# A change to a kernel

A Trainium2 kernel in raw Bass. Each change is traced through the code before it is run; then its result is given, and at the end why.

## The inputs

From the reference program:

~~~python
D_MODEL = 1024
BATCH = 1
SEQ = 256
DEPTH = 2
HEAD_DIM = 64
D_MIX = D_MODEL
POOL_WIDTH = D_MIX // 4
POOL_WINDOWS = (2, 4, 8, 16)
POOL_GROUP = POOL_WIDTH // len(POOL_WINDOWS)
MOBA_WIDTH = D_MIX // 4
MOBA_HEADS = MOBA_WIDTH // HEAD_DIM
MOBA_BLOCK = 256
MOBA_TOPK = 3
MOBA_QCHUNK = 32
DIL_WIDTH = D_MIX // 4
DIL_HEADS = DIL_WIDTH // HEAD_DIM
DILATIONS = ((128, 1), (512, 4), (2048, 16))
CONV_WIDTH = D_MIX - POOL_WIDTH - MOBA_WIDTH - DIL_WIDTH
CONV_KERNEL = 31
ROPE_THETA = 500000.0
ROPE_DIMS = HEAD_DIM // 4
D_FF = 2816
RMS_EPS = 1e-6
LN_EPS = 1e-5
NEG_INF = -1e30
OFF_POOL = 0
OFF_MOBA = OFF_POOL + POOL_WIDTH
OFF_DIL = OFF_MOBA + 3 * MOBA_WIDTH
OFF_CONV = OFF_DIL + 3 * DIL_WIDTH
D_IN = OFF_CONV + 2 * CONV_WIDTH
GRID_W = 64
CTX_LEN = 256
EPS = 1e-6
NEG_INF_2 = -1e30
MIX_WIDTH = D_MODEL
A_GROUPS = 4
A_CHUNK = 128
A_WIDTH = MIX_WIDTH // 2
A_GDIM = A_WIDTH // A_GROUPS
B_HEADS = 8
B_WIDTH = MIX_WIDTH - A_WIDTH
B_HDIM = B_WIDTH // B_HEADS
def setup_inputs(seed=0):
    out = dict(first_inputs(seed))
    for name, value in second_inputs(seed + 1).items():
        if name != "x":
            out[name + "_2"] = value
    return out
def setup_inputs(seed=0):
    import zlib
    import numpy as np
    out = dict(_drawn_inputs(seed))
    spreads = {}
    factors = {'conv_b': 6.396,
     'conv_ln_b': 8.0,
     'a_b_s_2': 3.235,
     'a_v_g_2': 5.624,
     'b_rpb_2': 6.343,
     'c_q_g_2': 8.0,
     'c_k_g_2': 8.0,
     'conv_b_2': 5.417}
    for name, (base, spread) in spreads.items():
        noise = np.random.default_rng([zlib.crc32(name.encode()), seed]).standard_normal(out[name].shape)
        drawn = base * np.exp(spread * noise) if base else spread * noise
        out[name] = __import__('jax').numpy.asarray(drawn.astype(out[name].dtype))
    for name, factor in factors.items():
        out[name] = (out[name] * factor).astype(out[name].dtype)
    return out
~~~

## The kernel

This version passes the check below. Parts that the changes do not touch are left out, as marked.

~~~python
from contextlib import ExitStack
import numpy as np
import concourse.bass as bass
from concourse import mybir
F = mybir.dt.float32
R = mybir.dt.float32r
I32 = mybir.dt.int32
ACT = mybir.ActivationFunctionType
ALU = mybir.AluOpType
AX = mybir.AxisListType.X
MUL, ADD, SUB = ALU.mult, ALU.add, ALU.subtract
DEPTH = 2
# ... lines 13 to 22 left out
    at, out = 0, {}
# ... lines 24 to 28 left out
    def __init__(self, sem, step):
        self.sem, self.step, self.count, self.at, self.known = sem, step, 0, {}, False
    def tick(self, key):
        self.count += self.step
        self.also(key)
        return self.sem, self.step
    def also(self, key):
        if not self.known:
            self.at[key] = self.count
# ... lines 38 to 70 left out
def program(nc, a, out):
    with ExitStack() as ctx:
        def sb(name, shape, dt=F):
            return ctx.enter_context(nc.sbuf_tensor("s_" + name, shape, dt))
# ... lines 75 to 77 left out
        X = sb("X", [128, 2, 8, 256])
        xh = sb("xh", [128, 8, 512], R)
        xl = sb("xl", [128, 8, 512], R)
        big = sb("big", [128, 11264])
        hh = sb("hh", [128, 2, 512], R)
        hl = sb("hl", [128, 2, 512], R)
        tmp = sb("tmp", [128, 6, 512])
        aux = sb("aux", [128, 2, 512])
# ... lines 86 to 93 left out
        st = sb("st", [128, 8, 16])
# ... lines 95 to 99 left out
        ps = [ctx.enter_context(nc.psum_tensor(f"ps{i}", [128, 512], F)) for i in range(8)]
        signals = []
        def signal(name, step=1):
            signals.append(Signal(ctx.enter_context(nc.semaphore("s_" + name)), step))
            return signals[-1]
        x_in, vec_in, ca_in, pos_in = (signal(n, 16) for n in ("x_in", "vec_in", "ca_in", "pos_in"))
# ... lines 106 to 112 stand in the diff
        half, shifted, y_out, table = (signal(n) for n in ("half", "shifted", "y_out", "table"))
        w_low, x_low, summed, scaled = (signal(n) for n in ("w_low", "x_low", "summed", "scaled"))
        normed, hidden, resid, tapped = (signal(n) for n in ("normed", "hidden", "resid", "tapped"))
        roped, masked, row_max, divided = (signal(n) for n in ("roped", "masked", "row_max", "divided"))
        modulated, angle, centred, mixed = (signal(n) for n in ("modulated", "angle", "centred", "mixed"))
        biased, cleared = (signal(n) for n in ("biased", "cleared"))
        def const(name):
            i, n = ca_at[name]
            return ca[:, i:i + n]
# ... lines 122 to 132 left out
        def pair(ap):
            return ap.rearrange("p (a t) -> p a t", t=256)
        def both(t):
            return t.unsqueeze(1).to_broadcast([128, 2, 256])
        def T(i):
            return tmp[:, i, :]
# ... lines 139 to 142 left out
        order = weight_order()
        unit = {nj: u for u, nj in enumerate(order)}
# ... lines 145 to 174 left out
        before = {("mix", 0): ("ffn1", 0), ("ffn2", 0): ("mix", 0), ("ffn1", 1): ("ffn2", 0), ("mix", 1): ("ffn1", 1),
                  ("ffn2", 1): ("mix", 1), ("final", 0, 0): ("ffn2", 1)}
# ... lines 177 to 182 left out
        qk = {n: big[:, 1084 + 512 * i:1596 + 512 * i] for i, n in enumerate(("qd", "kd", "qm", "km"))}
        vs = {n: big[:, 3132 + 512 * i:3644 + 512 * i].rearrange("p (a f) -> p a f", f=256)
              for i, n in enumerate(("vd", "vm"))}
        U = big[:, 9728:10272].rearrange("p (c t) -> p c t", t=272)
        W1 = big[:, 10272:10816].rearrange("p (c t) -> p c t", t=272)
        W2 = aux[:, :, :].rearrange("p a t -> p (a t)")[:, 0:544].rearrange("p (c t) -> p c t", t=272)
        cos1, sin1 = ropes[:, 0, :], ropes[:, 1, :]
        Qe = big[:, 0:2048].rearrange("p (c t) -> p c t", t=512)
        Ke = big[:, 2048:4096].rearrange("p (c t) -> p c t", t=512)
# ... lines 192 to 197 stand in the diff
        k_places = [big[:, 10240:10752], big[:, 10752:11264], cb[:, 768:1280], cb[:, 1280:1792]]
        fill_bank = {}
        mixer_bank = {x: 6 - n % 2 for n, x in enumerate(
            [("in", 7), ("in", 8), ("in", 0), ("in", 4), ("in", 5), ("rope", "qd"), ("in", 6), ("rope", "kd"), ("fill", 0),
             ("fill", 1), ("in", 1), ("in", 2), ("rope", "qm"), ("in", 3), ("rope", "km"), ("fill", 2), "pool",
             ("fill", 3), ("fill", 4), ("fill", 5), ("fill", 6), "mean", ("fill", 7), "stat", "rs", ("fill", 8)] + [("out", j) for j in range(4)])}
# ... lines 204 to 214 left out
        class Heads:
            def __init__(self, name, heads, E, PT, out_at, sbank, tbank, obank):
                self.name, self.heads, self.E, self.PT, self.out_at = name, heads, E, PT, out_at
                self.sbank, self.tbank, self.obank = sbank, tbank, obank
            def pair_of(self, p):
                return [(2 * p + i, self.heads[2 * p + i]) for i in range(2)]
            def e(self, h, q, W):
                return self.E[h % len(self.E)](q, 0, W)
            def pt(self, h):
                return self.PT[h % 2].rearrange("p (c t) -> p c t", t=256)
            def banks2(self, h):
                return self.heads[h]["W"][1] == 512
            def bank(self, h, q):
                return self.sbank[2 * q + h % 2] if self.banks2(h) else self.sbank[h % 2]
            def score(self, h, q):
                W, off = self.heads[h]["W"][q], 0 if self.banks2(h) else 256 * q
                return ps[self.bank(h, q)][:, off:off + W]
        def mixer_heads(l):
            heads = []
            for kind in "dm":
                for h in range(4):
                    rb, c = 64 * (h % 2), h // 2
                    mk = pair(one("dilated" if kind == "d" else "causal"))
                    heads.append({
# ... lines 239 to 243 left out
                        "k": lambda W, K=qk["k" + kind], rb=rb, c=c: K[rb:rb + 64, 256 * c:256 * c + W],
                        "v": lambda kc, kind=kind, h=h: vs["v" + kind][:, kc, 64 * h:64 * h + 64],
                        "qk_in": [roped[("mix", l), "q" + kind], roped[("mix", l), "k" + kind]],
                        "v_in": [copied[("mix", l), "v" + kind]]})
            return Heads(
                ("mix", l), heads,
# ... lines 250 to 279 stand in the diff
            heads = []
# ... lines 281 to 296 stand in the diff
            def load(*which):
                for name, j in which:
                    u = unit[name, j]
                    if u >= SLOTS:
                        sp.wait_ge(*w_low[u - SLOTS])
                    sp.dma_start(raw[:, u % SLOTS, :], a[name][j]).then_inc(*raw_in[u % SLOTS].tick(u))
            sp.dma_start(X[:, 1, :, :], a["x"]).then_inc(*x_in.tick(0))
            load(*order[0:1])
            sp.dma_start(ca[:, :], a["c_all"]).then_inc(*ca_in.tick(0))
            load(*order[1:3])
            sp.dma_start(ropes[:, 0, :].bitcast(I32), a["pos"]).then_inc(*pos_in.tick(0))
            load(*order[3:4])
            for f in range(2):
                sp.dma_start(ada_buf(f), a["w_ada"][f]).then_inc(*ada_in[f].tick(f))
            load(*order[4:10])
            sp.dma_start(cb[:, 0:c1_n], a["c_one"]).then_inc(*cb_in.tick("one"))
            second = unit["ffn2_gate", 12] + 3
            load(*order[10:second])
            sp.wait_ge(*product[("mix", 1), "out", 3])
            sp.dma_start(cb[:, 0:c2_n], a["c_two"]).then_inc(*cb_in.tick("two"))
# ... lines 317 to 331 stand in the diff
        def tensor(pe):
            freed = {}
            def claim(b):
                if b in freed:
                    pe.wait_ge(*freed[b])
            def mm(o, lhsT, rhs, start, stop):
                return pe.matmul(o, lhsT, rhs, start=start, stop=stop, skip_group_check=True)
# ... lines 339 to 346 left out
            def chunks(u, banks, keys, N, x_waits=None, k_major=False, lo=0, aside={}, at=None, last=True):
# ... lines 348 to 354 left out
                for n, (k, c) in enumerate(steps):
# ... lines 356 to 361 left out
                    off = (256 * c if one_bank else 0) if at is None else at[0]
# ... lines 363 to 368 left out
            def tokens(u, banks, keys, tiles, x_waits=None, together=False, aside={}, last=True, source=None):
# ... lines 370 to 375 left out
                for n, (k, i) in enumerate(steps):
# ... lines 377 to 385 left out
                    W, L = w_cols(u, k, 0, 256)
# ... lines 387 to 417 left out
            def stat(key, t, b, ready):
                pe.wait_ge(*ready)
                claim(b)
                for t_ in range(2):
                    for h in range(2):
                        at = 256 * h + 128 * t_
                        m = mm(ps[b][:, 2 * t_:2 * t_ + 2], T(t)[:, at:at + 128], const("mean1024")[:, 0:2],
                               t_ + h == 0, True)
                m.then_inc(*product.tick((key, "stat")))
                freed[b] = rooted[key]
# ... lines 428 to 543 left out
            def scores(H, p):
                for q in range(2):
                    for h, hd in H.pair_of(p):
                        if H.banks2(h) or q == 0:
                            claim(H.bank(h, q))
                        for w in hd["qk_in"]:
                            pe.wait_ge(*w)
                        mm(H.score(h, q), hd["q"](q), hd["k"](hd["W"][q]), True, True).then_inc(
                            *product.tick((H.name, "s", h, q)))
                        freed[H.bank(h, q)] = (masked if hd["mask"] else exped)[H.name, h, q if H.banks2(h) else 1]
            def turns(H, p):
                for h, hd in H.pair_of(p):
                    for q in range(2):
                        b = H.tbank[q]
                        claim(b)
                        pe.wait_ge(*divided[H.name, h, q])
                        e = H.e(h, q, hd["W"][q])
                        for kc in range(hd["W"][q] // 128):
                            m = pe.transpose(ps[b][:, 128 * kc:128 * kc + 128], e[:, 128 * kc:128 * kc + 128],
                                             const("ident"))
                        m.then_inc(*product.tick((H.name, "t", h, q)))
                        freed[b] = turned[H.name, h, q]
            def values(H, p):
                b = H.obank[p % len(H.obank)]
                claim(b)
                (h0, hd0), (h1, hd1) = H.pair_of(p)
                pe.wait_ge(*turned[H.name, h1, 1])
                for w in hd1["v_in"]:
                    pe.wait_ge(*w)
                nkc = hd0["W"][1] // 128
                for kc in range(nkc):
                    for h, hd in H.pair_of(p):
                        lo = 128 if hd["W"][0] <= 128 * kc else 0
                        r = 64 * (h % 2)
# ... lines 578 to 583 stand in the diff
                g = [0]
                def bank():
                    g[0] += 1
                    return 5 + g[0] % 2
                def project(j, after, x_waits=None, aside={}):
                    b = bank()
                    chunks(unit["w_in", 9 * l + j], [b], [(s, "in", j)], 256, x_waits, x_waits is not None, aside=aside)
                    freed[b] = after
                def rope(n, t):
# ... lines 593 to 595 left out
                    mm(ps[b][:, :], const("rope1"), T(t), True, True).then_inc(*product.tick((s, "rope", n)))
                    freed[b] = roped[s, n, "sin"]
                def value(j, n):
                    b = bank()
                    tokens(unit["w_in", 9 * l + j], [b], [(s, "in", j)], (0, 1))
                    freed[b] = copied[s, n]
# ... lines 602 to 680 left out
            def even():
# ... lines 682 to 714 left out
                project(4, [0, 1], [copied["even", "qk", 4, c] for c in range(2)])
                project(5, [2, 3], [copied["even", "qk", 5, c] for c in range(2)])
                gate(0, 4)
                gate(1, 5)
                project(6, [6, 7], [copied["even", "qk", 6, c] for c in range(2)])
# ... lines 720 to 735 stand in the diff
                out_proj(0, "w_out_ab", (0, 1), waits, {
                    (1, 1): {6: lambda: bound_stat(B[0], 0, 0), 11: lambda: bound_spread(B[0], 0, 2)},
                    (2, 1): {13: lambda: bound_stat(B[0], 1, 1)},
                    (3, 1): {2: lambda: bound_spread(B[0], 1, 3)}})
            def conv_ffn(l, streams, first_banks, first_aside, rotation, down_aside):
# ... lines 741 to 743 left out
                def banks():
                    r[0] += len(streams)
                    return [rotation[n % 8] for n in range(r[0] - len(streams), r[0])]
                for n, q in enumerate(streams):
                    for i in range(2):
                        u = unit["w_up", 22 * l + 11 * i]
                        keys = [(s, "up", i, 0, c) for c in range(len(streams))]
# ... lines 751 to 766 left out
            def odd():
# ... lines 768 to 819 left out
                def step3():
# ... lines 821 to 824 left out
                def step4():
                    turn("q2", 4, 2, 0, 512)
                    scale("q3", 0, 0)
                def step5():
                    turn("q3", 0, 3, 0, 512)
                chunks(u[2], [4], [("odd", "q", 2)], 256, aside={3: step0, 11: step1})
# ... lines 831 to 845 stand in the diff
                ffn("ffn1", l, ("mix", l))
                mixer(l)
# ... lines 848 to 870 left out
        def scalar(act):
# ... lines 872 to 877 left out
            def high_after(u):
                for n in given_to.get(u, ()):
                    high(n)
# ... lines 881 to 969 left out
            def exps(H, p):
                for h, hd in H.pair_of(p):
                    for q in range(2):
                        act.wait_ge(*row_max[H.name, h, q if H.banks2(h) else 1])
                        W, e = hd["W"][q], H.e(h, q, hd["W"][q])
                        if not hd["mask"] and h >= len(H.E):
                            act.wait_ge(*product[H.name, "t", h - len(H.E), 1])
                        c = cols(2 * h + q)
                        act.activation(e, e if hd["mask"] else H.score(h, q), ACT.Exp, bias=c[:, 0:1], scale=hd["scale"],
                                       accum_out=c[:, 2:3]).then_inc(*exped.tick((H.name, h, q)))
            def turned_out(H, p):
                for h, hd in H.pair_of(p):
                    for q in range(2):
                        act.wait_ge(*product[H.name, "t", h, q])
                        if p and q == 0:
                            act.wait_ge(*product[H.name, "o", p - 1])
                        W = hd["W"][q]
                        act.activation(H.pt(h)[:, 0:W // 128, 128 * q:128 * q + 128],
                                       ps[H.tbank[q]][:, 0:W].rearrange("p (c t) -> p c t", t=128),
                                       ACT.Copy).then_inc(*turned.tick((H.name, h, q)))
            def out_high(H, p):
# ... lines 991 to 996 stand in the diff
                g = [0]
                def bank():
                    g[0] += 1
                    return 5 + g[0] % 2
                def step(j, n, t):
                    b = bank()
                    act.wait_ge(*product[s, "in", j])
                    act.activation(T(t), ps[b][:, :], ACT.Copy).then_inc(*copied.tick((s, n)))
                    high_after(unit["w_in", 9 * l + j])
                def value(j, n):
                    b = bank()
                    act.wait_ge(*product[s, "in", j])
                    for t in range(2):
                        act.activation(vs[n][:, t, :], ps[b][:, 256 * t:256 * t + 256], ACT.Copy,
                                       scale=Rc[:, t:t + 1]).then_inc(*copied.tick((s, n)))
                    high_after(unit["w_in", 9 * l + j])
# ... lines 1013 to 1142 left out
            def even():
# ... lines 1144 to 1160 left out
                for j in (2, 3):
                    for n in range(2):
                        act.wait_ge(*product["even", "va", j, n])
                        act.activation(VA[:, 2 * n:2 * n + 2, 256 * (j - 2):256 * (j - 2) + 256],
                                       pair(ps[{0: 4, 1: 0}[n] + j - 2][:, :]), ACT.Gelu_apprx_tanh).then_inc(
                                           *gated.tick(("even", "va", j, n)))
                for j, banks in ((0, (2, 3)), (1, (6, 7))):
                    for c in range(2):
                        act.wait_ge(*product["even", "u", j, c])
                        act.activation(Ue[:, 2 * j + c, :], ps[banks[c]][:, :], ACT.Gelu_apprx_tanh).then_inc(
                            *gated.tick(("even", "u", j, c)))
                high_after(u[1])
                for t in range(4):
                    act.wait_ge(*centred["even", "var", t])
                    act.activation(cols(t)[:, 0:1], cols(t)[:, 7:8], ACT.Sqrt, bias=v("eps6")).then_inc(
                        *rooted.tick(("even", t)))
# ... lines 1177 to 1203 stand in the diff
                bound_bank(B[1], 0, 1, 2)
                high_after(uo[0])
                for j in range(1, 4):
# ... lines 1207 to 1221 left out
            def conv_ffn(l, streams, first_banks, rotation, chain):
# ... lines 1223 to 1227 left out
                def middle(i, j, bs):
                    for c, b in enumerate(bs):
# ... lines 1230 to 1234 left out
                        for k, sl in subs:
                            f = 22 * i + 2 * j + k
                            act.activation(pair(T(t))[:, sl, :], pair(ps[b][:, :])[:, sl, :], ACT.Identity,
                                           bias=v("conv_b_2", 44 * l + f), scale=v("conv_w_2", 132 * l + 44 + f)).then_inc(
# ... lines 1239 to 1270 left out
            def odd():
# ... lines 1272 to 1287 left out
                def root(x, n, at):
                    act.wait_ge(*product["odd", "root", {"k0": "k1", "q0": "q1"}.get(x, x)])
                    act.activation(hcol[:, 16 * n:16 * n + 8], ps[{"q3": 1}.get(x, 6)][:, at:at + 8], ACT.Sqrt,
                                   bias=v("eps6")).then_inc(*rooted.tick(("odd", x)))
# ... lines 1292 to 1306 left out
                for n in range(2):
                    act.wait_ge(*normed["odd", f"k{n}"])
                    act.activation(Ko[:, n, 256:512], T(n)[:, 256:512], ACT.Copy).then_inc(*copied.tick(("odd", "k ctx", n)))
# ... lines 1310 to 1312 left out
                for kv in range(4):
                    act.wait_ge(*roped["odd", "k"])
                    act.wait_ge(*copied["odd", "k ctx", 1])
                    act.activation(k_places[kv][0:64, :], Ko[64 * (kv % 2):64 * (kv % 2) + 64, kv // 2, :],
                                   ACT.Copy).then_inc(*copied.tick(("odd", "k", kv)))
                square("q3", 0, 5, ("odd", "q", 3))
                high_after(u[3])
# ... lines 1320 to 1337 stand in the diff
                    high_after(unit["w_out_c", j])
                bound_root(B, 0, 4)
# ... lines 1340 to 1380 left out
        def vector(dve):
# ... lines 1382 to 1385 left out
            def low_after(u):
                for n in given_to.get(u, ()):
                    low_part(n)
# ... lines 1389 to 1398 left out
                    dve.tensor_scalar(t[:, 128 * t_:128 * t_ + 128], const("ident"), R_[:, 2 + t_:3 + t_], 256.0, MUL,
                                      MUL).then_inc(*scaled.tick((key, "diag")))
# ... lines 1401 to 1419 left out
                    dve.tensor_scalar(T(4)[:, 128 * t:128 * t + 128], const("ident"), Rc[:, t:t + 1], 256.0, MUL,
                                      MUL).then_inc(*scaled.tick((s, "diag")))
# ... lines 1422 to 1507 left out
            def masks(H, p):
                for h, hd in H.pair_of(p):
# ... lines 1510 to 1524 left out
                    for q in range(2):
                        c = cols(2 * h + q)
                        if hd["mask"]:
                            dve.wait_ge(*masked[H.name, h, q])
                            src = H.e(h, q, hd["W"][q])
                        else:
                            dve.wait_ge(*product[H.name, "s", h, q if H.banks2(h) else 1])
                            src = H.score(h, q)
# ... lines 1533 to 1540 left out
            def divide(H, p):
                for h, hd in H.pair_of(p):
                    for q in range(2):
                        c = cols(2 * h + q)
                        dve.wait_ge(*exped[H.name, h, q])
                        dve.reciprocal(c[:, 3:4], c[:, 2:3]).then_inc(*divided.tick((H.name, h, q, "r")))
                    for q in range(2):
                        e, c = H.e(h, q, hd["W"][q]), cols(2 * h + q)
                        dve.wait_ge(*divided[H.name, h, q, "r"])
                        dve.tensor_scalar(e, e, c[:, 3:4], None, MUL).then_inc(*divided.tick((H.name, h, q)))
            def out_low(H, p):
# ... lines 1552 to 1557 stand in the diff
                at = mixer_bank
                dve.wait_ge(*copied[s, "roots"])
                dve.wait_ge(*product[s, "in", 7])
                dve.tensor_tensor(hc[:, :, 30:286], pair(ps[at["in", 7]][:, :]), both(Rb), MUL).then_inc(
                    *mixed.tick((s, "a")))
                low_after(unit["w_in", 9 * l + 7])
                dve.wait_ge(*product[s, "in", 8])
                dve.tensor_tensor(pair(T(4)), pair(ps[at["in", 8]][:, :]), both(Rb), MUL).then_inc(*mixed.tick((s, "g")))
                dve.wait_ge(*copied["sin", 0])
                dve.tensor_tensor(cosR, cos1, Rb, MUL).then_inc(*mixed.tick((s, "cos")))
                dve.tensor_tensor(sinR, sin1, Rb, MUL).then_inc(*mixed.tick((s, "sin")))
# ... lines 1569 to 1579 left out
                def conv(n):
                    for k, c in taps[:n]:
                        wk = v("conv_w", 62 * l + 2 * k + c)
                        src = hc[:, c, k:k + 256]
# ... lines 1584 to 1609 left out
                        window((g, "sum"), dve.tensor_tensor(dst[:, :, lo:272], src[:, :, lo:272],
                                                             src[:, :, lo - sh:272 - sh], ADD))
# ... lines 1612 to 1745 left out
            def even():
# ... lines 1747 to 1770 left out
                for t in range(4):
                    src, c = VA[:, t, :], cols(t)
# ... lines 1773 to 1780 left out
                    dve.tensor_scalar(src, src, c[:, 6:7], c[:, 1:2], SUB, MUL).then_inc(*centred.tick(("even", "y", t)))
                    dve.wait_ge(*centred["even", "y", t])
                    dve.tensor_tensor(src, src, two("a_v_g"), MUL).then_inc(*centred.tick(("even", t)))
                bs = two("a_b_s").rearrange("p (g i) -> p g i", g=4)
                low_after(u[1])
                for g, b in ((0, 4), (1, 5), (2, 0), (3, 3)):
# ... lines 1787 to 1790 left out
                    dve.tensor_tensor(t.rearrange("p (n i) -> p n i", i=128),
                                      ps[b][:, :].rearrange("p (n i) -> p n i", i=128),
                                      bs[:, g, :].unsqueeze(1).to_broadcast([128, 4, 128]), ADD).then_inc(
                                          *mixed.tick(("even", "gate", g)))
# ... lines 1795 to 1814 stand in the diff
                for b in range(1, 4):
                    bound_sum(B[0], b)
# ... lines 1817 to 1883 left out
            def odd():
# ... lines 1885 to 1894 left out
                low_after(u[4])
                cos2, sin2 = two("cos2"), two("sin2")
                def root(x, t, n):
                    c = hcol[:, 16 * n:16 * n + 16]
# ... lines 1899 to 1907 stand in the diff
                def turn_q(j, t, b):
                    x = ("odd", f"q{j}")
                    dve.wait_ge(*normed[x])
                    dve.wait_ge(*roped[("odd", "q", j - 2) if j >= 2 else ("odd", "k")])
                    rope_pair(x, ("odd", "turn", f"q{j}"), T(t), b, big[:, 512 * j:512 * j + 512], cos2, sin2,
# ... lines 1913 to 1916 left out
                    dve.tensor_tensor(T(5)[:, at], ps[2][:, at], sin2, MUL).then_inc(*roped.tick(("odd", x, "sin")))
                    dve.tensor_tensor(Ko[:, n, 0:256], T(n)[:, 0:256], cos2, MUL).then_inc(*roped.tick(("odd", x, "cos")))
# ... lines 1919 to 1933 left out
                for kv in range(4):
                    dve.wait_ge(*roped["odd", "k"])
                    dve.wait_ge(*copied["odd", "k ctx", 1])
                    dve.tensor_copy(k_places[kv][64:128, :], Ko[64 * (kv % 2):64 * (kv % 2) + 64, kv // 2, :]).then_inc(
# ... lines 1938 to 1940 left out
                scale("q2", 4, 0, ("odd", "q", 2))
                root("q3", 0, 2)
                low_after(u[3])
# ... lines 1944 to 1957 stand in the diff
                    bound_sum(B, b)
                    low_after(unit["w_out_c", b])
# ... lines 1960 to 1995 left out
        def gpsimd(pool):
            pool.memset(cpad[:, :, :], 0.0).then_inc(*cleared.tick("cpad"))
            for l in range(DEPTH):
                pool.wait_ge(*cleared["u", 0] if l else cleared["cpad"])
                pool.wait_ge(*x_low[("ffn1", l), "h", 10])
# ... lines 2001 to 2003 left out
                    pool.wait_ge(*product[("mix", 0), "pool"])
                pool.memset(U[:, :, 0:16], 0.0).then_inc(*cleared.tick(("u", l)))
# ... lines 2006 to 2015 stand in the diff
        for x in signals:
            x.known, x.count = True, 0
# ... lines 2018 to 2063 left out
    qc, kc = np.arange(64)[:, None], np.arange(64)[None, :]
# ... lines 2065 to 2091 left out
    const = np.broadcast_to(np.array([[1e-6, 1e-5]], np.float32), (128, 2))
# ... lines 2093 to 2133 left out
~~~

## The check

Each version is built for the chip and then run in the instruction-level simulator with its race detector on. The run must end, and the outputs must be finite and agree with the reference within bounds. A version can fail by a data race, a semaphore race, a deadlock, NaN or inf, wrong values, a read of memory that it has not written, or a refusal by the build. The simulator fills memory that was never written with NaN and refuses most reads of bytes that still belong to an earlier tile. The race detector takes semaphore waits and drains, with what follows from them, as order. Queue order serves between TensorE's matmuls and transposes, except in the row-tile case below; on another engine it does not order a compute instruction's write after an earlier compute instruction's read, whatever the distance. It also counts as data races, when nothing orders them, two engines on one PSUM bank and 32-partition quadrant, reads included; two matmuls from different row tiles of one tiling mode into one bank and quadrant; and two Pool instructions in which different Q7 cores both read or both write the same 16 partitions, the cores being counted from each operand's start partition. A wait on an engine's compute instruction covers its earlier compute instructions. Most reads of SBUF or PSUM bytes last written under another tensor's name are refused, padding included.

## Change 1, to the kernel above

~~~diff
--- before.py
+++ after.py
@@ -106,7 +106,7 @@
         cb_in, ctx_in, out_done = (signal(n, 16) for n in ("cb_in", "ctx_in", "out_done"))
         raw_in = [signal(f"raw_in{i}", 16) for i in range(SLOTS)]
         ada_in = [signal(f"ada_in{i}", 16) for i in range(2)]
-        bias_in = [signal(f"bias_in{i}", 16) for i in range(2)]
+        bias_in = [signal(f"bias_in{i}", 16) for i in range(4)]
         product = signal("product")
         w_high, x_high, squared, rooted = (signal(n) for n in ("w_high", "x_high", "squared", "rooted"))
         gated, copied, exped, turned = (signal(n) for n in ("gated", "copied", "exped", "turned"))
@@ -192,6 +192,7 @@
         Ve = big[:, 4096:6144].rearrange("p (a f) -> p a f", f=512)
         Ue = big[:, 6144:8192].rearrange("p (c t) -> p c t", t=512)
         VA = big[:, 8192:10240].rearrange("p (a f) -> p a f", f=512)
+        bias_at = [aux[:, 0, :], aux[:, 1, :], big[:, 10240:10752], big[:, 10752:11264]]
         Qo = big[:, 0:2048].rearrange("p (c t) -> p c t", t=256)
         Ko = big[:, 2048:3072].rearrange("p (c t) -> p c t", t=512)
         Vo = big[:, 3072:4096].rearrange("p (a f) -> p a f", f=256)
@@ -250,30 +251,48 @@
                 [lambda q, lo, hi, i=i: X[:, 1, 2 * i + q, lo:hi] for i in range(4)],
                 [big[:, 4156 + 512 * i:4668 + 512 * i] for i in range(2)],
                 lambda p: mix_at(4 + p if p < 2 else p), (0, 1), (2, 3), (4,))
+        class Attention:
+            def __init__(self, name, heads, E, PT, out_at, sbank, tbank, obank):
+                self.name, self.heads, self.E, self.PT, self.out_at = name, heads, E, PT, out_at
+                self.sbank, self.tbank, self.obank = sbank, tbank, obank
+                self.units = []
+                for p in range(len(heads) // 2):
+                    self.units += [(p, 0), (p, 1)] if heads[2 * p]["keys"] == 512 else [(p, None)]
+            def pair_of(self, u):
+                p = self.units[u][0]
+                return [(i, self.heads[2 * p + i]) for i in range(2)]
+            def ends(self, u):
+                return self.units[u][1] != 0
+            def last_of(self, p):
+                return max(u for u, (n, _) in enumerate(self.units) if n == p)
+            def parts(self, u):
+                q = self.units[u][1]
+                return [(0, 0, 256), (1, 256, 256)] if q is None else [(q, 0, 512)]
+            def bank(self, u, i):
+                return self.sbank[2 * (u % 2) + i]
+            def e(self, u, i):
+                return self.E[2 * (u % 2) + i]
+            def stat(self, u, what, i=0, j=0, n=1):
+                k = {"max": 0, "sum": 4, "over": 8}[what] + len(self.parts(u)) * i + j
+                return st[:, u % 8, k:k + n]
+            def pt(self, u, i):
+                t = self.PT[i].rearrange("p (c t) -> p c t", t=256)
+                q = self.units[u][1]
+                return t[:, 2 * (u % 2):2 * (u % 2) + 2, :] if q is None else t[:, 0:4, 128 * q:128 * q + 128]
         def even_heads():
             heads = []
-            for h in range(8):
-                rb, c = 64 * (h % 2), h // 2
+            for h in range(16):
+                rb, c, ctx_ = 64 * (h % 2), h % 8 // 2, h // 8
                 heads.append({
-                    "W": (512, 512), "scale": 1.0,
-                    "mask": lambda q, h=h: [(0, 256, pair(aux[:, h % 2, :])[:, q, :]), (256, 512, None)],
-                    "mask_in": [biased[h]],
-                    "q": lambda q, rb=rb, c=c: Qe[rb:rb + 64, c, 128 * q:128 * q + 128],
-                    "k": lambda W, rb=rb, c=c: Ke[rb:rb + 64, c, 0:W],
-                    "v": lambda kc, h=h: Ve[:, kc, 64 * h:64 * h + 64],
-                    "qk_in": [copied["even", "qk", 7, 1]], "v_in": [copied["even", "v", h // 4, 1]]})
-            for h in range(8):
-                rb, c = 64 * (h % 2), h // 2
-                heads.append({
-                    "W": (256, 256), "scale": 0.125, "mask": None,
-                    "q": lambda q, rb=rb, c=c: Qe[rb:rb + 64, c, 256 + 128 * q:384 + 128 * q],
-                    "k": lambda W, rb=rb, c=c: Ke[rb:rb + 64, c, 256:256 + W],
-                    "v": lambda kc, h=h: Ve[:, 2 + kc, 64 * h:64 * h + 64],
-                    "qk_in": [copied["even", "qk", 7, 1]], "v_in": [copied["even", "v", h // 4, 1]]})
-            return Heads(
-                "even", heads,
-                [lambda q, lo, hi, i=i: big[:, 8192 + 1024 * i + 512 * q + lo:8192 + 1024 * i + 512 * q + hi]
-                 for i in range(3)] + [lambda q, lo, hi: tmp[:, 4 + q, lo:hi]],
+                    "keys": 256 if ctx_ else 512,
+                    "mask": None if ctx_ else lambda q, h=h: pair(bias_at[h % 4])[:, q, :],
+                    "mask_in": [] if ctx_ else [biased[h]],
+                    "q": lambda q, rb=rb, c=c, o=256 * ctx_: Qe[rb:rb + 64, c, o + 128 * q:o + 128 * q + 128],
+                    "k": Ke[rb:rb + 64, c, 256 * ctx_:512],
+                    "v": lambda kc, h=h, o=2 * ctx_: Ve[:, o + kc, 64 * (h % 8):64 * (h % 8) + 64],
+                    "qk_in": [copied["even", "qk", 7, 1]], "v_in": [copied["even", "v", h % 8 // 4, 1]]})
+            return Attention(
+                "even", heads, [big[:, 8192 + 512 * i:8704 + 512 * i] for i in range(4)],
                 [tmp[:, 2 * i:2 * i + 2, :].rearrange("p a t -> p (a t)") for i in range(2)],
                 lambda p: out_both(4 + p % 4, 256 * (p // 4)), (0, 1, 2, 3), (4, 5), (6, 7))
         def odd_heads():
@@ -281,16 +300,14 @@
             for h in range(16):
                 kv, rb, c = h // 4, 64 * (h % 2), h // 2
                 heads.append({
-                    "W": (512, 512), "scale": 0.125, "mask": None,
+                    "keys": 512, "mask": None,
                     "q": lambda q, rb=rb, c=c: Qo[rb:rb + 64, c, 128 * q:128 * q + 128],
-                    "k": lambda W, rb=rb, kv=kv: k_places[kv][rb:rb + 64, 0:W],
+                    "k": k_places[kv][rb:rb + 64, :],
                     "v": lambda kc, kv=kv: Vo[:, kc, 64 * kv:64 * kv + 64],
                     "qk_in": [roped["odd", "q", c // 2], copied["odd", "k", 3], mixed["odd", "k", 3]],
                     "v_in": [copied["odd", "v", 1]]})
-            return Heads(
-                "odd", heads,
-                [lambda q, lo, hi, i=i: big[:, 4096 + 1024 * i + 512 * q + lo:4096 + 1024 * i + 512 * q + hi]
-                 for i in range(4)],
+            return Attention(
+                "odd", heads, [big[:, 4096 + 512 * i:4608 + 512 * i] for i in range(4)],
                 [big[:, 8192 + 1024 * i:9216 + 1024 * i] for i in range(2)],
                 lambda p: out_both(p, 0), (0, 1, 2, 3), (4, 5), (6, 7))
         def sync(sp):
@@ -317,15 +334,15 @@
             sp.dma_start(X[:, 1, :, :], a["ctx"]).then_inc(*ctx_in.tick(0))
             wo = unit["w_out_ab", 0]
             load(*order[second:wo + 1])
-            for h in range(2):
-                sp.dma_start(aux[:, h, :], a["bias"][h]).then_inc(*bias_in[h].tick(h))
+            for h in range(4):
+                sp.dma_start(bias_at[h], a["bias"][h]).then_inc(*bias_in[h].tick(h))
             load(*order[wo + 1:wo + 3])
-            for p in range(1, 4):
-                load(order[wo + 2 + p])
-                for h in (2 * p, 2 * p + 1):
-                    sp.wait_ge(*masked["even", h - 2, 1])
-                    sp.dma_start(aux[:, h % 2, :], a["bias"][h]).then_inc(*bias_in[h % 2].tick(h))
-            load(*order[wo + 6:])
+            for h in range(4, 8):
+                if h % 2 == 0:
+                    load(order[wo + 1 + h // 2])
+                sp.wait_ge(*masked["even", h // 2 * 2 - 3, h % 2])
+                sp.dma_start(bias_at[h % 4], a["bias"][h]).then_inc(*bias_in[h % 4].tick(h))
+            load(*order[wo + 5:])
             sp.wait_ge(*resid["f", 1, 0, 3])
             sp.dma_start(out, X[:, 0, :, :]).then_inc(*out_done.tick(0))
             sp.wait_ge(*out_done[0])
@@ -578,6 +595,50 @@
                         m = mm(ps[b][r:r + 64, lo:256], hd["v"](kc), H.pt(h)[:, kc, lo:256], kc == 0, kc == nkc - 1)
                 m.then_inc(*product.tick((H.name, "o", p)))
                 freed[b] = x_low[H.name, "o", p]
+            def unit_scores(A, u):
+                for j, (q, off, n) in enumerate(A.parts(u)):
+                    for i, hd in A.pair_of(u):
+                        if j == 0:
+                            claim(A.bank(u, i))
+                            for w in hd["qk_in"]:
+                                pe.wait_ge(*w)
+                        mm(ps[A.bank(u, i)][:, off:off + n], hd["q"](q), hd["k"], True, True).then_inc(
+                            *product.tick((A.name, "s", u, i)))
+                        freed[A.bank(u, i)] = exped[A.name, u, i]
+            def unit_turns(A, u):
+                for i, hd in A.pair_of(u):
+                    b = A.tbank[i]
+                    claim(b)
+                    pe.wait_ge(*divided[A.name, u, i])
+                    for c in range(4):
+                        m = pe.transpose(ps[b][:, 128 * c:128 * c + 128], A.e(u, i)[:, 128 * c:128 * c + 128],
+                                         const("ident"))
+                    m.then_inc(*product.tick((A.name, "t", u, i)))
+                    freed[b] = turned[A.name, u, i]
+            def unit_values(A, u):
+                p, q = A.units[u]
+                b = A.obank[p % 2]
+                if q != 1:
+                    claim(b)
+                pe.wait_ge(*turned[A.name, u, 1])
+                at = slice(0, 256) if q is None else slice(128 * q, 128 * q + 128)
+                n = 2 if q is None else 4
+                for kc in range(n):
+                    for i, hd in A.pair_of(u):
+                        for w in hd["v_in"]:
+                            pe.wait_ge(*w)
+                        m = mm(ps[b][64 * i:64 * i + 64, at], hd["v"](kc), A.pt(u, i)[:, kc, :], kc == 0, kc == n - 1)
+                m.then_inc(*product.tick((A.name, "v", u)))
+                if A.ends(u):
+                    product.also((A.name, "o", p))
+                    freed[b] = x_low[A.name, "o", p]
+            def attend(A, n):
+                if n < len(A.units):
+                    unit_scores(A, n)
+                if n >= 3:
+                    unit_values(A, n - 3)
+                if 2 <= n < len(A.units) + 2:
+                    unit_turns(A, n - 2)
             def mixer(l):
                 s = ("mix", l)
                 H = mixer_heads(l)
@@ -720,16 +781,14 @@
                 gate(2, 0)
                 project(7, [1, 2], [copied["even", "qk", 7, c] for c in range(2)])
                 gate(3, 3)
-                for i in range(10):
-                    if i < 8:
-                        scores(H, i)
-                    if i < 2:
-                        tokens(u[8 + i], [6, 7], [("even", "v", i, 0), ("even", "v", i, 1)], (0, 1, 2, 3))
-                        freed[6], freed[7] = copied["even", "v", i, 0], copied["even", "v", i, 1]
-                    if i >= 2:
-                        values(H, i - 2)
-                    if 1 <= i < 9:
-                        turns(H, i - 1)
+                def value(i):
+                    tokens(u[8 + i], [6, 7], [("even", "v", i, 0), ("even", "v", i, 1)], (0, 1, 2, 3))
+                    freed[6], freed[7] = copied["even", "v", i, 0], copied["even", "v", i, 1]
+                value(0)
+                for n in range(len(H.units) + 3):
+                    if n == 2:
+                        value(1)
+                    attend(H, n)
                 B = [("m", 0, q) for q in range(2)]
                 waits = [[[mixed["even", "x", k]] if k < 4 else [x_low["even", "o", 4 * q + k - 4]] for k in range(8)]
                          for q in range(2)]
@@ -831,15 +890,11 @@
                 freed[4] = copied["odd", "q", 2]
                 chunks(u[3], [5], [("odd", "q", 3)], 256, aside={3: step2})
                 freed[5] = copied["odd", "q", 3]
-                tokens(u[5], [6, 7], [("odd", "v", 0), ("odd", "v", 1)], (0, 1, 2, 3), aside={1: step3, 9: step4, 17: step5})
+                tokens(u[5], [6, 7], [("odd", "v", 0), ("odd", "v", 1)], (0, 1, 2, 3),
+                       aside={1: step3, 9: step4, 17: step5, 23: lambda: attend(H, 0), 25: lambda: attend(H, 1)})
                 freed[6], freed[7] = copied["odd", "v", 0], copied["odd", "v", 1]
-                for i in range(10):
-                    if i < 8:
-                        scores(H, i)
-                    if i >= 2:
-                        values(H, i - 2)
-                    if 1 <= i < 9:
-                        turns(H, i - 1)
+                for n in range(2, len(H.units) + 3):
+                    attend(H, n)
                 out_proj(1, "w_out_c", (0,), [[[x_low["odd", "o", k]] for k in range(8)]], {})
             C = ("pre", 0, 1)
             for l in range(DEPTH):
@@ -991,6 +1046,36 @@
                 act.wait_ge(*product[H.name, "o", p])
                 act.activation(H.out_at(p)[0], ps[H.obank[p % len(H.obank)]][:, 0:256],
                                ACT.Copy).then_inc(*x_high.tick((H.name, "o", p)))
+            def unit_exps(A, u):
+                for i, hd in A.pair_of(u):
+                    act.wait_ge(*row_max[A.name, u, i])
+                    if u >= 2:
+                        act.wait_ge(*product[A.name, "t", u - 2, i])
+                    for j, (q, off, n) in enumerate(A.parts(u)):
+                        act.activation(A.e(u, i)[:, off:off + n], ps[A.bank(u, i)][:, off:off + n], ACT.Exp,
+                                       bias=A.stat(u, "max", i, j), accum_out=A.stat(u, "sum", i, j)).then_inc(
+                                           *exped.tick((A.name, u, i)))
+            def unit_turned(A, u):
+                for i, hd in A.pair_of(u):
+                    act.wait_ge(*product[A.name, "t", u, i])
+                    if u >= 2:
+                        act.wait_ge(*product[A.name, "v", u - 2])
+                    src = ps[A.tbank[i]][:, :]
+                    if A.units[u][1] is None:
+                        src, dst = (src.rearrange("p (q c t) -> p q c t", q=2, t=128),
+                                    A.pt(u, i).rearrange("p c (q t) -> p q c t", t=128))
+                    else:
+                        src, dst = src.rearrange("p (c t) -> p c t", t=128), A.pt(u, i)
+                    act.activation(dst, src, ACT.Copy).then_inc(*turned.tick((A.name, u, i)))
+            def attend(A, n, between=None):
+                if 1 <= n <= len(A.units):
+                    unit_exps(A, n - 1)
+                if between:
+                    between()
+                if n >= 3 and A.ends(n - 3):
+                    out_high(A, A.units[n - 3][0])
+                if 2 <= n < len(A.units) + 2:
+                    unit_turned(A, n - 2)
             def mixer(l):
                 s = ("mix", l)
                 H = mixer_heads(l)
@@ -1177,27 +1262,22 @@
                 for j, banks in ((4, (0, 1)), (5, (2, 3)), (6, (6, 7)), (7, (1, 2))):
                     for c in range(2):
                         act.wait_ge(*product["even", "u", j, c])
-                        act.activation((Qe if j < 6 else Ke)[:, 2 * (j % 2) + c, :], ps[banks[c]][:, :],
-                                       ACT.Copy).then_inc(*copied.tick(("even", "qk", j, c)))
+                        act.activation((Qe if j < 6 else Ke)[:, 2 * (j % 2) + c, :], ps[banks[c]][:, :], ACT.Copy,
+                                       scale=1.0 if j < 6 else 0.125).then_inc(*copied.tick(("even", "qk", j, c)))
                     high_after(u[j])
-                for i in range(10):
-                    if i < 8:
-                        exps(H, i)
-                    if i < 2:
-                        for n in range(2):
-                            act.wait_ge(*product["even", "v", i, n])
-                            act.activation(Ve[:, 2 * n:2 * n + 2, 256 * i:256 * i + 256], pair(ps[6 + n][:, :]),
-                                           ACT.Copy).then_inc(*copied.tick(("even", "v", i, n)))
-                        high_after(u[8 + i])
-                    if 1 <= i < 5:
-                        g = i - 1
-                        act.wait_ge(*mixed["even", "u", g])
-                        act.wait_ge(*product["unit", u[9]])
-                        act.activation(xh[:, g, :], Ue[:, g, :], ACT.Copy).then_inc(*x_high.tick(("even", "x", g)))
-                    if i >= 2:
-                        out_high(H, i - 2)
-                    if 1 <= i < 9:
-                        turned_out(H, i - 1)
+                def value(i):
+                    for n in range(2):
+                        act.wait_ge(*product["even", "v", i, n])
+                        act.activation(Ve[:, 2 * n:2 * n + 2, 256 * i:256 * i + 256], pair(ps[6 + n][:, :]),
+                                       ACT.Copy).then_inc(*copied.tick(("even", "v", i, n)))
+                    high_after(u[8 + i])
+                def gated_high(g):
+                    act.wait_ge(*mixed["even", "u", g])
+                    act.wait_ge(*product["unit", u[9]])
+                    act.activation(xh[:, g, :], Ue[:, g, :], ACT.Copy).then_inc(*x_high.tick(("even", "x", g)))
+                value(0)
+                for n in range(len(H.units) + 3):
+                    attend(H, n, (lambda: value(1)) if n == 2 else (lambda: gated_high(n - 3)) if 3 <= n < 7 else None)
                 B = [("m", 0, q) for q in range(2)]
                 uo = [unit["w_out_ab", j] for j in range(4)]
                 bound_bank(B[0], 0, 0, 2)
@@ -1320,18 +1400,15 @@
                 copy("q2", 4, 4, "q_g", ("odd", "q", 2))
                 root("q3", 2, 0)
                 copy("q3", 0, 5, "q_g", ("odd", "q", 3))
+                attend(H, 0)
+                attend(H, 1)
                 for n in range(2):
                     act.wait_ge(*product["odd", "v", n])
                     act.activation(Vo[:, 2 * n:2 * n + 2, :], pair(ps[6 + n][:, :]), ACT.Copy).then_inc(
                         *copied.tick(("odd", "v", n)))
                 high_after(u[5])
-                for i in range(10):
-                    if i < 8:
-                        exps(H, i)
-                    if i >= 2:
-                        out_high(H, i - 2)
-                    if 1 <= i < 9:
-                        turned_out(H, i - 1)
+                for n in range(2, len(H.units) + 3):
+                    attend(H, n)
                 B = ("m", 1, 0)
                 for j in range(4):
                     bound_bank(B, j, j, 2)
@@ -1552,6 +1629,39 @@
                 high, low = H.out_at(p)
                 dve.wait_ge(*x_high[H.name, "o", p])
                 dve.tensor_tensor(low, ps[H.obank[p % len(H.obank)]][:, 0:256], f32(high), SUB).then_inc(*x_low.tick((H.name, "o", p)))
+            def unit_maxima(A, u):
+                for i, hd in A.pair_of(u):
+                    S, parts = ps[A.bank(u, i)], A.parts(u)
+                    dve.wait_ge(*product[A.name, "s", u, i])
+                    if hd["mask"]:
+                        for w in hd["mask_in"]:
+                            dve.wait_ge(*w)
+                        dve.tensor_tensor(S[:, 0:256], S[:, 0:256], hd["mask"](parts[0][0]), ADD).then_inc(
+                            *masked.tick((A.name, u, i)))
+                        dve.wait_ge(*masked[A.name, u, i])
+                    if u >= 8:
+                        dve.wait_ge(*divided[A.name, u - 8, 1])
+                    n = len(parts)
+                    dve.tensor_reduce(A.stat(u, "max", i, 0, n), S[:, :].rearrange("p (j w) -> p j w", j=n) if n > 1 else
+                                      S[:, :], AX, ALU.max, negate=True).then_inc(*row_max.tick((A.name, u, i)))
+            def unit_divide(A, u):
+                n = len(A.parts(u))
+                dve.wait_ge(*exped[A.name, u, 1])
+                dve.reciprocal(A.stat(u, "over", n=2 * n), A.stat(u, "sum", n=2 * n)).then_inc(
+                    *divided.tick((A.name, u, "r")))
+                dve.wait_ge(*divided[A.name, u, "r"])
+                for i, hd in A.pair_of(u):
+                    for j, (q, off, w) in enumerate(A.parts(u)):
+                        e = A.e(u, i)[:, off:off + w]
+                        dve.tensor_scalar(e, e, A.stat(u, "over", i, j), None, MUL).then_inc(
+                            *divided.tick((A.name, u, i)))
+            def attend(A, n):
+                if 2 <= n < len(A.units) + 2:
+                    unit_divide(A, n - 2)
+                if n < len(A.units):
+                    unit_maxima(A, n)
+                if n >= 3 and A.ends(n - 3):
+                    out_low(A, A.units[n - 3][0])
             def mixer(l):
                 s = ("mix", l)
                 H = mixer_heads(l)
@@ -1795,20 +1905,16 @@
                     dve.wait_ge(*mixed["even", "gate", g])
                     dve.wait_ge(*gated["even", "u", g // 2, g % 2])
                     dve.tensor_tensor(Ue[:, g, :], t, Ue[:, g, :], MUL).then_inc(*mixed.tick(("even", "u", g)))
-                for i in range(10):
-                    if 1 <= i < 9:
-                        divide(H, i - 1)
-                    if i < 8:
-                        masks(H, i)
-                    if i < 2:
-                        low_after(u[8 + i])
-                    if 1 <= i < 5:
-                        g = i - 1
+                low_after(u[8])
+                for n in range(len(H.units) + 3):
+                    attend(H, n)
+                    if n == 2:
+                        low_after(u[9])
+                    if 4 <= n < 8:
+                        g = n - 4
                         dve.wait_ge(*x_high["even", "x", g])
                         dve.tensor_tensor(xl[:, g, :], Ue[:, g, :], f32(xh[:, g, :]), SUB).then_inc(
                             *mixed.tick(("even", "x", g)))
-                    if i >= 2:
-                        out_low(H, i - 2)
                 B = [("m", 0, q) for q in range(2)]
                 uo = [unit["w_out_ab", j] for j in range(4)]
                 low_after(uo[0])
@@ -1899,9 +2005,9 @@
                     dve.wait_ge(*rooted["odd", x])
                     dve.reciprocal(c[:, 8:16], c[:, 0:8]).then_inc(*scaled.tick(("odd", x, "r")))
                     dve.wait_ge(*scaled["odd", x, "r"])
-                    dve.tensor_copy(T(t).rearrange("p (n f) -> p n f", f=64),
-                                    c[:, 8:16].unsqueeze(2).to_broadcast([128, 8, 64])).then_inc(
-                                        *scaled.tick(("odd", x)))
+                    dve.tensor_scalar(T(t).rearrange("p (n f) -> p n f", f=64),
+                                      c[:, 8:16].unsqueeze(2).to_broadcast([128, 8, 64]), 0.125 if x[0] == "k" else 1.0,
+                                      None, MUL).then_inc(*scaled.tick(("odd", x)))
                 def scale(x, t, b, key):
                     dve.wait_ge(*copied[key])
                     dve.tensor_tensor(T(t), T(t), ps[b][:, :], MUL).then_inc(*normed.tick(("odd", x)))
@@ -1944,14 +2050,11 @@
                 turn_q(2, 4, 2)
                 scale("q3", 0, 0, ("odd", "q", 3))
                 turn_q(3, 0, 3)
+                attend(H, 0)
+                attend(H, 1)
                 low_after(u[5])
-                for i in range(10):
-                    if 1 <= i < 9:
-                        divide(H, i - 1)
-                    if i < 8:
-                        masks(H, i)
-                    if i >= 2:
-                        out_low(H, i - 2)
+                for n in range(2, len(H.units) + 3):
+                    attend(H, n)
                 B = ("m", 1, 0)
                 low_after(unit["w_out_c", 0])
                 for b in range(1, 4):
@@ -2006,10 +2109,10 @@
             pool.wait_ge(*cleared["u", 1])
             pool.wait_ge(*cb_in["two"])
             for h in range(8):
-                pool.wait_ge(*bias_in[h % 2][h])
+                pool.wait_ge(*bias_in[h % 4][h])
                 if h:
                     pool.wait_ge(*biased[h - 1])
-                t = pair(aux[:, h % 2, :])
+                t = pair(bias_at[h % 4])
                 pool.tensor_tensor(t, t, both(two("near")), ADD).then_inc(*biased.tick(h))
         for f in (sync, tensor, scalar, vector, gpsimd):
             f(Counting())
~~~

### Trace

1. Hunks, in order.
 - `bias_in` grows from 2 to 4 DMA semaphores.
 - `bias_at` names four bias places: two rows of aux and big[10240:11264].
 - `Attention` works in units: (pair, query half) with 512 keys, or a whole pair with 256. It indexes `st`, `E`, `PT` and banks. The even E shrinks to big[8192:10240], the odd E to big[4096:6144].
 - sync: bias and load order.
 - tensor: `unit_scores`, `unit_turns`, `unit_values`, `attend`; even and odd loops, with odd scores as asides 23 and 25.
 - scalar: `unit_exps`, `unit_turned`, `attend`; Ke scaled by 0.125.
 - vector: `unit_maxima`, `unit_divide`, `attend`; odd `root` multiplies K by 0.125.
 - gpsimd: `bias_at[h % 4]`.

2. Bias reuse. Does the second bias in a place arrive before the first is consumed? For h=4 the wait is `masked["even", 4//2*2-3, 0]` = unit 1, i=0: pair 0, q=1, the second half of head 0. For h=5 it is (1,1); for h=6, (3,0), head 2; for h=7, (3,1). Each is the last DVE read of its place, and the counter also covers unit 0 or 2. Pool waits 16 for h=0..3 and 32 for h=4..7, and the second 16 cannot be posted before the first is consumed.

3. First DMA into big[10240:11264]. Earlier users printed are U (to 10272) and W1 (to 10816) of the mixer. SP has already passed `sp.wait_ge(*product[("mix", 1), "out", 3])`, which follows the mixer's pooling. Further users in lines left out cannot be judged. The old E[2] covered these columns; the new E stops at 10240, so no exp overwrites a bias. The odd `k_places` come after the even attention.

4. Loads. Formerly wo+3, wo+4, wo+5 came inside the loop. Now h=4 loads `wo+1+2` = wo+3, h=6 loads wo+4, then `order[wo+5:]`: none lost or doubled. Can SP and DVE block each other? wo+3 goes out without a masked wait; wo+4 after DVE trip n=1, and DVE's `low_after(u[9])` runs at n=2. Only a need for wo+5 there would cycle (it waits for trip n=3). `given_to` is left out; u[9] is at most a few units ahead of wo, so such reach is improbable.

5. Cross-engine loop. Trip n: PE scores(n), values(n-3), turns(n-2); ACT exps(n-1), out_high(n-3), turned(n-2); DVE divide(n-2), maxima(n), out_low(n-3). First trips: n=0 scores/maxima 0; n=1 scores 1, exps 0, maxima 1; n=2 `value(1)`, scores 2 (banks 0,1, freed by exped 0), divide 0, turns 0, turned 0. Middle n=7: scores 7 need exped 5 from ACT trip 6; values 4 need turned 4 from ACT trip 6; turns 5 need divided 5, DVE's first act in trip 7, resting on exped 5. Last, even: 12 units, n=14 gives values(11) and out_high(11). Every need points to an earlier trip or an earlier act within the trip, so no cycle appears.

6. Banks. Scores use 0,1 on even units and 2,3 on odd; i=0 takes rows 0-63 and i=1 rows 64-127, so row tiles never share a bank. A context unit writes [0:256] and [256:512] of one bank; the second `start` clears bits, not data, as the Trainium skill's PSUM page says. DVE waits on the (s,u,i) key, whose recorded count is that of the second tick. Mask add, reduce and exp on a bank are chained by masked, row_max and exped.

7. E reuse: unit u overwrites u-2 after `product[A.name, "t", u - 2, i]`. The even E lies on VA: gate matmuls precede scores on PE, and row_max carries that completion to ACT. Closed.

8. PT layout. Main units take columns 128q of all four chunks; context units take two chunks in full width. Question: unit 8 writes chunks 0-1, columns 0-255, while unit 7 used columns 128-255; yet the code waits only `"v", u - 2` = 6. At ACT n=10, `A.ends(7)` holds, so `out_high(A, 3)` first waits `product[H.name, "o", p]`, recorded by `product.also` after values(7). That runs before `unit_turned(A, n - 2)`, so the write is ordered. Unit 9 waits v 7, and unit 10 waits v 8.

9. Output banks: q=0 or None claims, q=1 does not, but fills columns 128:256 of the same pair's bank before anyone reads. i=0 and i=1 take different quadrants, so interleaved starts do not clear each other's bits. The next claim of the bank waits x_low of pair p-2, after both ACT and DVE reads.

10. Transposed order: E chunk c is 2q+kc for context; source `(q c t)`, destination `p c (q t) -> p q c t`. Values read `[:, kc, :]` 256 wide into 0:256. Shapes agree.

11. Statistics: one part gives max 0-1, sum 4-5, over 8-9; two parts give 0-3, 4-7, 8-11. `reciprocal` over 2n columns matches. Row reuse at u=8 waits `divided[A.name, u - 8, 1]`, covering DVE's scalar reads; ACT's accumulator write follows row_max. For u<8 the even `cols` reads were waited on through centred and rooted.

12. Values. Ke is scaled whole (j=6,7), so masked and context scores both get 0.125; bias is added unscaled. The old scale in `masks` is left out, though the old context scale of 0.125 fits. For odd, `x[0] == "k"` selects k0 and k1, and `Ko` takes both rope and context halves from that scaled T. Multiplying by a power of two is exact.

13. xh overwrite: `gated_high` at n=3..6 waits `product["unit", u[9]]`; DVE's xl at n=4..7 follows x_high. Out rows 4..7 begin at n=4, after that.

14. Odd asides. Step 23 follows step5 at 17, so the claims of banks 0-3 see their final owners. ACT's exps(0) precedes the Vo copies and needs only row_max 0. DVE's turn_q(3) needs step5, already issued. K copies precede on both engines. Tokens use 6,7 only. PE's remaining tokens wait on no later DVE work. Step counts of `tokens` are left out; four tiles by eight k give 32, above 25.

15. Weighing: no printed line fails. The riskiest new access is unit 8's write into PT, closed by out_high's wait on "o" 3; next is the DMA to big[10240:11264], whose history is partly unprinted. The forecast is a pass.

Verdict before the run: it passes the check (chance of passing: 82 in 100).

### Result

The version deadlocked.

~~~text
DeadlockException: Deadlock detected!
simulate(): machine quiescent with 27 timeline(s) still parked — deadlock:
  core 0 I-12725: parked on SemWait { wait: SyncWait { sync_type: semaphore, id: 140, ant_name: Some("s_divided"), wait_mode: sem_ge_imm, wait_value: Some(110), wait_reg: None }, receive_overhead_ns: 29 }
  core 0 I-17500: parked on SemWait { wait: SyncWait { sync_type: semaphore, id: 116, ant_name: Some("s_product"), wait_mode: sem_ge_imm, wait_value: Some(625), wait_reg: None }, receive_overhead_ns: 8 }
  core 0 I-20813: parked on SemWait { wait: SyncWait { sync_type: semaphore, id: 117, ant_name: Some("s_w_high"), wait_mode: sem_ge_imm, wait_value: Some(214), wait_reg: None }, receive_overhead_ns: 7 }
[cut]
~~~

## Trying a fix

The message, cut after three lines, shows waits on divided 110, product 625 and w_high 214. Two mixers tick divided 32 times each and even 8*3+4*5 = 44, so 110 is unit 0, i=0 of odd: PE stands in `unit_turns`. DVE, before divide 0, likely waits in `low_after(u[5])` for ACT's `high_after(u[5])`. ACT then stands at `product["odd", "v", n]`. The change's `product.tick((A.name, "v", u))` makes that same key for odd units 0 and 1, and the counting pass keeps the later count. ACT thus waits for `unit_values` instead of the projection; values 0 follows the parked turns 0. Even's projection keys have four parts and escape. The repair must give the unit values a key of their own, at the tick and in `unit_turned`.

~~~diff
--- before.py
+++ after.py
@@ -629,5 +629,5 @@
                             pe.wait_ge(*w)
                         m = mm(ps[b][64 * i:64 * i + 64, at], hd["v"](kc), A.pt(u, i)[:, kc, :], kc == 0, kc == n - 1)
-                m.then_inc(*product.tick((A.name, "v", u)))
+                m.then_inc(*product.tick((A.name, "unit v", u)))
                 if A.ends(u):
                     product.also((A.name, "o", p))
@@ -1060,5 +1060,5 @@
                     act.wait_ge(*product[A.name, "t", u, i])
                     if u >= 2:
-                        act.wait_ge(*product[A.name, "v", u - 2])
+                        act.wait_ge(*product[A.name, "unit v", u - 2])
                     src = ps[A.tbank[i]][:, :]
                     if A.units[u][1] is None:
~~~

With distinct keys ACT's two waits return to the ticks of `tokens`, which PE has already passed, so ACT copies Vo, reaches `high_after(u[5])` and frees DVE for divide 0 and PE for turns 0. No tick is added, so counts stay. The other new keys printed do not collide. The odd attention past unit 0 has not yet run, so a race or a wrong value there could still show; the printed waits close its reuses. Chance of passing: 88 in 100.

The patched version passed the check.

The run confirms the key collision as the fault and shows no further failure under this check; the patched version was not run on a chip. It cures the fault, drops only the wait that could not be met and gives up no part of the change. The forecast's "The odd attention past unit 0 has not yet run" is false: scores 1 and 2 precede the parked `unit_turns(A, 0)`. That no left-out line ticks `divided` is a guess. The lines that look a key up, that tick the keys inside `tokens` and that wait in `low_after` are left out too, so the engines placed at the waits for 625 and 214 are inferred.

## Why change 1 failed

The rule comes from the code: `also` runs `self.at[key] = self.count` while counting, so a key names the last tick that took it, and every wait on that key, printed earlier or later, asks for that count. Before the change `values` ticked only `(H.name, "o", p)`, which met no token key. The waits are real semaphores in a cycle, and the Trainium skill's page on debugging hangs lists unsatisfiable waits, so a chip would hang too (not run).

The trace in hindsight. Step 14 fell short: its "ACT's exps(0) precedes the Vo copies and needs only row_max 0" is true, but it checked the order around the copies and not the copies' own wait, assuming that `product["odd", "v", n]` still meant the token matmuls. Writing out `product.tick((A.name, "v", u))` with `A.name` equal to "odd" beside `[("odd", "v", 0), ("odd", "v", 1)]` shows the same three-element tuple.

Step 6 had already used the fact that a key keeps its last tick, "whose recorded count is that of the second tick", so the rule was in hand. Step 5's "Every need points to an earlier trip or an earlier act within the trip, so no cycle appears" followed the trips and left out the odd `Vo` copies between ACT's `attend(H, 1)` and its trip 2, so it is false for the odd loop. Step 15's "no printed line fails" is false for the same reason: the colliding tick and the token keys are both printed.

To carry over. When a change adds ticks to a signal whose counts are looked up by key, with the last tick winning, write out the new keys for every name they take and compare them with all keys already ticked on that signal.
